# A change to a kernel

A Trainium2 kernel in Tile. Each change is traced through the code before it is run; then its result is given, and at the end why.

## The inputs

From the reference program:

~~~python
D_MODEL = 1024
BATCH = 1
SEQ = 1024
DEPTH = 1
CHUNK = 64
N_META = 16
Q_BLOCK = 128
D_CONV = 512
CONV_WIDTH = 31
N_HEADS = 8
QK_NOPE = 64
QK_ROPE = 32
V_HEAD = 64
D_ATTN = N_HEADS * V_HEAD
Q_LORA = 384
KV_LORA = 256
ROPE_THETA = 10000.0
D_MIX = D_CONV + D_ATTN
D_IN = 2 * D_CONV + Q_LORA + KV_LORA + QK_ROPE
D_FF = 2816
FFN_CONV_WIDTH = 3
EPS = 1e-6
NEG = -1e30
kernel_name = 'hymba_conformer_mla_convffn_block'
_first_inputs = setup_inputs
_narrow_inputs = setup_inputs
~~~

The reference program's inputs, by name, type and shape:

~~~text
x: float32 [1, 1024, 1024]
meta_tokens: float32 [16, 1024]
mix_norm_g: float32 [1, 1024]
w_in: float32 [1, 1024, 1696]
q_norm_g: float32 [1, 384]
w_uq: float32 [1, 384, 768]
kv_norm_g: float32 [1, 256]
w_ukv: float32 [1, 256, 1024]
conv_w: float32 [1, 31, 512]
conv_b: float32 [1, 512]
conv_ln_g: float32 [1, 512]
conv_ln_b: float32 [1, 512]
conv_out_g: float32 [1, 512]
attn_out_g: float32 [1, 512]
w_out: float32 [1, 1024, 1024]
ffn_norm_g: float32 [1, 1024]
w_ffn_up: float32 [1, 1024, 5632]
ffn_conv_w: float32 [1, 3, 5632]
ffn_conv_b: float32 [1, 5632]
w_ffn_down: float32 [1, 2816, 1024]
final_norm_g: float32 [1024]
~~~

## The kernel

This version passes the check below. Parts that the changes do not touch are left out, as marked.

~~~python
from contextlib import ExitStack
import numpy as np
import concourse.bass as bass
import concourse.tile as tile
from concourse import mybir
from concourse.masks import make_identity
from concourse._compat import with_exitstack
F32 = mybir.dt.float32
F32R = mybir.dt.float32r
I32 = mybir.dt.int32
AF = mybir.ActivationFunctionType
ALU = mybir.AluOpType
AX = mybir.AxisListType
PSUM = bass.MemoryType.PSUM
DRAM = bass.MemoryType.DRAM
P = 128
D = 1024
SEQ = 1024
NMETA = 16
T = NMETA + SEQ
TP = T + 16
Q0 = 14
NQ = T - Q0
CHUNK = 64
DC = 512
NTAP = 31
H = 8
DN = 64
DR = 32
DV = 64
QL = 384
KL = 256
FF = 2816
NFF = FF // P
EPS = 1e-6
NEG = -(2.0 ** 100)
SCALE = float((DN + DR) ** -0.5)
ROPE_THETA = 10000.0
NPAGES = 43
KT = [(0, 80)] + [(80 + 128 * i, 128) for i in range(7)] + [(976, 80)]
KG = [(0, 3), (3, 6), (6, 9)]
QT = [(16 + 128 * j, 128) for j in range(8)]
BLK = [(14, 336), (336, 720), (720, 1040)]
UNITS = [
    [(14, 336), (336, 720), (720, 1040)],
    [(80, 560), (560, 1040)],
    [(208, 620), (620, 1040)],
    [(336, 720), (720, 1040)],
    [(464, 720), (720, 1040)],
    [(592, 1040)],
    [(720, 1040)],
    [(848, 1040)],
    [(912, 1040)],
]
UCH = [(0, 342), (342, 684), (684, 1026)]
def mask_rows():
    pos = np.arange(TP)
    chunk = np.where(pos < NMETA, 0, 1 + (pos - NMETA) // CHUNK)
    real = pos < T
    qrows, krows = [], []
    for c in range(16):
        qrows.append(chunk == c)
        krows.append(chunk == c + 1)
    for qc, kc in (((3,), (4, 5)), ((9,), (10, 11)), ((14, 15), (16,))):
        qrows.append(np.isin(chunk, qc))
        krows.append(np.isin(chunk, kc))
    qm = np.where(np.array(qrows) & real, np.float32(NEG), np.float32(0)).astype(np.float32)
    km = (np.array(krows + [np.ones(TP, bool)]) & real).astype(np.float32)
    return qm, km
NMASK = 19
RM = DN + DR + NMASK
def rope_tables():
    inv_freq = (1.0 / (np.float32(ROPE_THETA) ** (np.arange(0, DR, 2, dtype=np.float32) / np.float32(DR)))).astype(np.float32)
    ang = np.arange(TP, dtype=np.float32)[:, None] * inv_freq[None, :]
    return np.cos(ang).astype(np.float32), np.sin(ang).astype(np.float32)
@with_exitstack
def block_kernel(ctx: ExitStack, tc: tile.TileContext, a: dict, out: bass.AP):
    nc = tc.nc
    V, S, G, PE, SY = nc.vector, nc.scalar, nc.gpsimd, nc.tensor, nc.sync
    cpool = ctx.enter_context(tc.tile_pool(name="consts", bufs=1))
    pages = ctx.enter_context(tc.tile_pool(name="pages", bufs=NPAGES))
    tiny = ctx.enter_context(tc.tile_pool(name="tiny", bufs=16))
    psum = ctx.enter_context(tc.tile_pool(name="psum", bufs=8, space=PSUM))
    dram = ctx.enter_context(tc.tile_pool(name="dram", bufs=1, space=DRAM))
    front = ExitStack()
    small = front.enter_context(tc.tile_pool(name="small", bufs=2))
    make = ExitStack()
    early = make.enter_context(tc.tile_pool(name="early", bufs=3))
    prob = []
    back = []
    cnt = [0]
    def nm(s):
        cnt[0] += 1
        return f"{s}_{cnt[0]}"
    def page(name, shape, dt=F32):
        return pages.tile(shape, dt, name=nm(name), tag="pg")
    def aux(name, shape, dt=F32):
        if not back:
            return page(name, shape, dt)
        return back[0].tile(shape, dt, name=nm(name), tag="aux")
    def halfpage(name, shape):
        return small.tile(shape, F32, name=nm(name), tag="half", bufs=1)
    def ea(name, tag, shape):
        return early.tile(shape, F32, name=nm(name), tag=tag)
    def pb(name, tag, shape, dt=F32):
        return prob[0].tile(shape, dt, name=nm(name), tag=tag, bufs=3 if tag == "p32" else 4)
    def ti(name, n=16):
        return tiny.tile([P, n], F32, name=nm(name), tag="ti")
    def bank(name):
        return psum.tile([P, 512], F32, name=nm(name), tag="b")
    def f(x):
        return x.bitcast(F32)
    ident = cpool.tile([P, P], F32, name="ident")
    make_identity(nc, ident)
    cosq = cpool.tile([P, 9, 16], F32, name="cosq")
    mixT = cpool.tile([P, 8], F32, name="mixT")
    sinq = cpool.tile([P, 9, 16], F32, name="sinq")
    krall = early.tile([P, 9, 2, 16], F32, name="krall", bufs=1)
    G.memset(krall, 0.0)
    latT = cpool.tile([P, 5], F32, name="latT")
    outT = cpool.tile([P, 8], F32, name="outT")
    convw = cpool.tile([P, 4, NTAP + 1], F32, name="convw")
    convc = cpool.tile([P, 4, 15], F32, name="convc")
    ffnw = cpool.tile([P, 2 * NFF, 4], F32, name="ffnw")
    def transpose(dst, src, n):
        PE.transpose(out=dst, in_=src, identity=ident[:n, :n])
    def mm3(ps, terms, first=True, last=True):
        n = len(terms)
        for i, (wh, wl, xh, xl) in enumerate(terms):
            PE.matmul(ps, lhsT=wh, rhs=xh, start=(first and i == 0), stop=False)
            PE.matmul(ps, lhsT=wh, rhs=xl, start=False, stop=False)
            PE.matmul(ps, lhsT=wl, rhs=xh, start=False, stop=(last and i == n - 1))
    def split_ps(hi, lo, ps):
        S.activation(hi, ps, AF.Copy)
        V.tensor_tensor(lo, ps, f(hi), ALU.subtract)
    epst = cpool.tile([P, 1], F32, name="epst")
    G.memset(epst, EPS)
    def rsqrt(r, ss, scale, w, n=P, eps=EPS, root=False, eng=V):
        v, t = ti("v", w)[:n], ti("t", w)[:n]
        if root:
            S.activation(t, ss, AF.Sqrt, scale=scale, bias=epst[:n])
            V.reciprocal(r, t)
        else:
            i = ti("i", w)[:n]
            V.tensor_scalar(v, ss, scale, eps, ALU.mult, ALU.add)
            V.tensor_scalar(i.bitcast(I32), v.bitcast(I32), 1, None, ALU.logical_shift_right)
            V.tensor_scalar(r.bitcast(I32), i.bitcast(I32), -1, 0x5F3759DF, ALU.mult, ALU.add)
        eng.tensor_scalar(v, ss, -0.5 * scale, -0.5 * eps, ALU.mult, ALU.add)
        for _ in range(1 if root else 3):
            if w == 1:
                V.scalar_tensor_tensor(t, r, r, v, ALU.mult, ALU.mult)
            else:
                eng.tensor_tensor(t, r, r, ALU.mult)
                eng.tensor_tensor(t, t, v, ALU.mult)
            if eng is V:
                V.scalar_tensor_tensor(r, t, 1.5, r, ALU.add, ALU.mult)
            else:
                eng.tensor_scalar(t, t, 1.5, None, ALU.add)
                eng.tensor_tensor(r, t, r, ALU.mult)
    w_in_k = a["w_in"].rearrange("(k p) c -> p k c", p=P)
    queue, ready = [], {}
    def want(key, src, shape):
        queue.append((key, src, shape))
    for m in range(4):
        want(("g", m), a["w_ag"][4 + m], [P, 8, P])
        want(("a", m), a["w_ag"][m], [P, 8, P])
    for k0 in (0, 3, 6):
        kk = min(3, 8 - k0)
        want(("kv", k0), w_in_k[:, k0:k0 + kk, 2 * DC + QL:], [P, kk, KL + DR])
    for k0 in (0, 2, 4, 6):
        want(("cq", k0), w_in_k[:, k0:k0 + 2, 2 * DC:2 * DC + QL], [P, 2, QL])
        want("uqr", a["w_uqr"].rearrange("(k p) c -> p k c", p=P), [P, 3, 256])
    uqn = a["w_uqn"].rearrange("(k p) c -> p k c", p=P)
    want(("uqn", 0), uqn[:, :, :256], [P, 3, 256])
    want("uk", a["w_uk"].rearrange("(k p) c -> p k c", p=P), [P, 2, 512])
    want(("uqn", 1), uqn[:, :, 256:], [P, 3, 256])
    want("uv", a["w_uv"].rearrange("(k p) c -> p k c", p=P), [P, 2, 512])
    for k in range(8):
        want(("out", k), a["w_out"][k * P:(k + 1) * P], [P, D])
    for i in range(NFF):
        want(("up", i), a["w_up"][i], [P, 8, P])
        want(("up", NFF + i), a["w_up"][NFF + i], [P, 8, P])
    for half in range(2):
        for k in range(NFF):
            want(("down", half, k), a["w_down"][k * P:(k + 1) * P], [P, D])
    at = {key: i for i, (key, _, _) in enumerate(queue)}
    loaded, issued, raws = [0], [0], {}
    def load(upto):
        while loaded[0] < min(upto, len(queue)):
            key, src, shape = queue[loaded[0]]
            loaded[0] += 1
            raws[key] = aux("raw", shape)
            SY.dma_start(out=raws[key], in_=src)
    def fetch(upto, eng=None):
        while issued[0] < min(upto, len(queue)):
            key, src, shape = queue[issued[0]]
            issued[0] += 1
            load(issued[0])
            raw = raws.pop(key)
            new = aux if key == ("up", 2 * NFF - 1) else page
            wh, wl = new("wh", shape, F32R), new("wl", shape, F32R)
            if key[0] == "out":
                V.tensor_scalar(raw, raw, outT[:, key[1]:key[1] + 1], None, ALU.mult)
            if eng is None:
                S.activation(wh, raw, AF.Copy)
            else:
                eng.tensor_copy(wh, raw)
            G.tensor_tensor(wl, raw, f(wh), ALU.subtract)
            ready[key] = (wh, wl)
    def weight(key, ahead=3):
        fetch(at[key] + 1 + ahead)
        return ready[key]
    def load_x(i):
        pos, n = KT[i]
        xt = page("xt", [P, D])
        if i == 0:
            SY.dma_start(out=xt[:NMETA], in_=a["meta_tokens"])
            SY.dma_start(out=xt[NMETA:80], in_=a["x"][0:64])
        elif i == 8:
            G.memset(xt[64:80], 0.0)
            SY.dma_start(out=xt[:64], in_=a["x"][960:1024])
        else:
            SY.dma_start(out=xt, in_=a["x"][pos - NMETA:pos - NMETA + n])
        return xt
    ACH = [(0, 336), (336, 720), (720, 1040)]
    accs = []
    def glu(m, c, u, ahead=3):
        gh, gl = weight(("g", m), ahead)
        ah, al = weight(("a", m), ahead)
        c0, c1 = ACH[c]
        w = c1 - c0
        pg_ = bank("pg")
        mm3(pg_[:, :w], [(gh[:, k], gl[:, k], nH[k][:, c0:c1], nL[k][:, c0:c1]) for k in range(8)])
        sg = ea("sg", "sg", [P, w])
        S.activation(sg, pg_[:, :w], AF.Sigmoid)
        pa = bank("pa")
        mm3(pa[:, :w], [(ah[:, k], al[:, k], nH[k][:, c0:c1], nL[k][:, c0:c1]) for k in range(8)])
        return V.tensor_tensor(u[:, 16 + c0:16 + c1], pa[:, :w], sg, ALU.mult).ins
    def glu_page():
        u = page("u", [P, TP])
        G.memset(u[:, :16], 0.0)
        return u
    def conv31(m, u):
        acc = page("acc", [P, NQ])
        accs.append(acc)
        n = NQ // 2
        even, odd = u[:, 0:TP:2], u[:, 1:TP:2]
        y0, y1 = acc[:, 0:NQ:2], acc[:, 1:NQ:2]
        d = halfpage("d", [P, TP // 2 - 1])
        V.tensor_scalar(y1, odd[:, 15:15 + n], convw[:, m, 30:31], convw[:, m, 31:32], ALU.mult, ALU.add)
        for k in range(15):
            V.scalar_tensor_tensor(y1, odd[:, k:k + n], convc[:, m, k:k + 1], y1, ALU.mult, ALU.add)
        V.tensor_tensor(d, even[:, 1:], odd[:, :TP // 2 - 1], ALU.subtract)
        V.tensor_tensor(even, even, odd, ALU.subtract)
        for k in range(16):
            V.scalar_tensor_tensor(y0, even[:, k:k + n], convw[:, m, 2 * k:2 * k + 1], y0 if k else y1, ALU.mult, ALU.add)
        for k in range(15):
            V.scalar_tensor_tensor(y1, d[:, k:k + n], convw[:, m, 2 * k + 1:2 * k + 2], y1, ALU.mult, ALU.add)
    nH, nL = [], []
    us = []
# ... lines 261 to 263 left out
    SY.dma_start(out=mixT, in_=a["mix_norm_gT"])
# ... lines 265 to 268 left out
    def stats_x(g):
        ss, xns = ti("ss", 3), []
        stats[g] = ss, xns
        if g == 2:
            G.memset(ss, 1.0)
        for j, i in enumerate(range(*KG[g])):
            n = KT[i][1]
            xn = page("xn", [P, D])
            xns.append(xn)
            S.activation(xn[:n], x_tiles[i][:n], AF.Square, accum_out=ss[:n, j:j + 1])
            yield
    stats = {}
    def norm_x(g):
        ss, xns = stats[g]
        r = ti("r", 3)
        rsqrt(r, ss, 1.0 / D, 3, root=(g == 1))
        for j, i in enumerate(range(*KG[g])):
            n = KT[i][1]
            V.tensor_scalar(xns[j][:n], x_tiles[i][:n], r[:n, j:j + 1], None, ALU.mult)
        return xns
    def norm_each(g):
        xns = []
        for i in range(*KG[g]):
            n = KT[i][1]
            xn, ss, r = page("xn", [P, D]), ti("ss", 1), ti("r", 1)
            S.activation(xn[:n], x_tiles[i][:n], AF.Square, accum_out=ss[:n])
            rsqrt(r[:n], ss[:n], 1.0 / D, 1, n, root=True)
            V.tensor_scalar(xn[:n], x_tiles[i][:n], r[:n], None, ALU.mult)
            xns.append(xn)
        return xns
# ... lines 299 to 321 left out
        for _ in stats_x(1):
# ... lines 323 to 326 left out
        for _ in range(2):
# ... lines 328 to 335 left out
    SY.dma_start(out=convw, in_=a["conv_wb"])
    SY.dma_start(out=cosq, in_=a["cos"].rearrange("(i p) c -> p i c", p=P))
    SY.dma_start(out=sinq, in_=a["sin"].rearrange("(i p) c -> p i c", p=P))
    SY.dma_start(out=latT, in_=a["lat_gT"])
    SY.dma_start(out=outT, in_=a["out_gT"])
    SY.dma_start(out=ffnw, in_=a["ffn_conv_wb"])
# ... lines 342 to 352 left out
    def glu3(c):
        if c == 0:
            us.append(glu_page())
        glu(3, c, us[-1])
        if c == 2:
            conv31(3, us[-1])
    def rope(dst, ps, i, n, g):
        ta = ea("ropea", "ta", [P, g, 2, 16])
        tb = ea("ropeb", "tb", [P, g, 2, 16])
        cb = cosq[:n, i, :].unsqueeze(1).unsqueeze(1).broadcast_to([n, g, 2, 16])
        sb = sinq[:n, i, :].unsqueeze(1).broadcast_to([n, g, 16])
        V.tensor_tensor(ta[:n], ps, cb, ALU.mult)
        V.tensor_tensor(tb[:n, :, 0, :], ps[:, :, 1, :], sb, ALU.mult)
        V.tensor_tensor(tb[:n, :, 1, :], ps[:, :, 0, :], sb, ALU.mult)
        G.tensor_tensor(dst[:, :, 0, :], ta[:n, :, 0, :], tb[:n, :, 0, :], ALU.subtract)
        G.tensor_tensor(dst[:, :, 1, :], ta[:n, :, 1, :], tb[:n, :, 1, :], ALU.add)
    class Latent:
        def __init__(self, name, width, step, extra):
            self.name, self.width, self.step, self.extra = name, width, step, extra
            self.tot = width + extra
            self.cH, self.cL = [], []
            self.work = {}
# ... lines 375 to 441 left out
    def rot_multiply(g, odd):
        rts = []
        wrh, wrl = weight("uqr", 4)
        for i in range(*KG[g]):
            pos, n = KT[i]
            ps = bank("pr")
            mm3(ps[:n, :256], [(cqH[k][:, pos:pos + n], cqL[k][:, pos:pos + n], wrh[:, k], wrl[:, k]) for k in range(3)])
            rt = ea("rt", "odd" if odd else "even", [P, 256])
            rope(rt[:n].rearrange("p (g x c) -> p g x c", g=H, x=2), ps[:n, :256].rearrange("p (g x c) -> p g x c", g=H, x=2), i, n, H)
            rts.append(rt)
        return rts
# ... lines 453 to 466 left out
    def rot(g, odd):
        rts[g] = rot_multiply(g, odd)
# ... lines 469 to 476 left out
    for i, step in enumerate(steps):
# ... lines 478 to 480 left out
    qmask_d = dram.tile([NMASK, TP], F32, name="qmask_d")
    kmask_d = dram.tile([NMASK + 1, TP], F32, name="kmask_d")
    SY.dma_start(out=qmask_d, in_=a["qmask"])
    SY.dma_start(out=kmask_d, in_=a["kmask"])
    qh_d = dram.tile([H, DN + DR, T], F32, name="qh_d")
    ql_d = dram.tile([H, DN + DR, T], F32, name="ql_d")
    kh_d = dram.tile([H, DN, TP], F32, name="kh_d")
    kl_d = dram.tile([H, DN, TP], F32, name="kl_d")
    krh_d = dram.tile([DR, TP], F32, name="krh_d")
    krl_d = dram.tile([DR, TP], F32, name="krl_d")
    SY.dma_start(out=krh_d, in_=f(kvH[2]))
    SY.dma_start(out=krl_d, in_=f(kvL[2]))
    mix_a_pages, mix_b_pages = {}, {}
    def mix_page(pages_, t, name):
        j = t // 2
        if j not in pages_:
            pages_[j] = page(name, [P, 2, DC] if t < 8 else [2, 1, DC])
        return pages_[j]
    def mixa(t):
        return mix_page(mix_a_pages, t, "mixa")[:P if t < 8 else 2, t % 2]
    def mixb(t):
        return mix_page(mix_b_pages, t, "mixb")[:P if t < 8 else 2, t % 2]
    first = []
# ... lines 504 to 517 left out
        SY.dma_start(out=f(kh)[DN:DN + DR], in_=krh_d)
        SY.dma_start(out=f(qh)[DN + DR:RM, Q0:T], in_=qmask_d[:, Q0:T])
        SY.dma_start(out=f(kh)[DN + DR:RM + 1], in_=kmask_d)
# ... lines 521 to 527 left out
        SY.dma_start(out=f(kl)[DN:], in_=krl_d)
        return qh, ql, kh, kl
    def spill_rotary():
        for h in range(2, H):
            q, r0 = h // 4, slice((h % 4) * DR, (h % 4 + 1) * DR)
            SY.dma_start(out=qh_d[h, DN:, Q0:T], in_=f(rqH[q])[r0, Q0:T])
            SY.dma_start(out=ql_d[h, DN:, Q0:T], in_=f(rqL[q])[r0, Q0:T])
    anchor = [None]
    def max_pass(tiles):
# ... lines 537 to 555 left out
        pt = bank("mt")
        PE.transpose(out=pt[:9, :P], in_=m, identity=ident)
        mr = small.tile([9, P], F32R, name=nm("mr"), tag="mr")
        S.activation(mr, pt[:9, :P], AF.Copy, scale=-1.0)
        SY.dma_start(out=f(qh)[RM:RM + 1, 16:T], in_=f(mr)[:8])
        shifts.append(SY.dma_start(out=f(qh)[RM:RM + 1, Q0:16], in_=f(mr)[8:9, :2]).ins)
    stream = [(h, i, c0, c1) for h in range(H) for i in range(9) for c0, c1 in UNITS[i]]
    LAST = (2, 5, 8)
    accb, oTs, probs = {}, {}, {}
    def score(u):
        h, i, c0, c1 = u
# ... lines 567 to 569 left out
        R = DN + DR
        ps = bank("st")
# ... lines 572 to 586 left out
    PLV = [4, 4, 4, 3, 3, 2, 2, 2]
    def weigh(u):
        h, i, c0, c1 = u
# ... lines 590 to 593 left out
        for b, (lo, hi) in enumerate(BLK):
# ... lines 595 to 604 left out
            if i == LAST[b]:
                if b == 0:
                    oTs[h] = page("oT", [DV + 1, TP])
                S.activation(oTs[h][:, lo:hi], accb[h, b][:DV + 1, :hi - lo], AF.Copy)
    def collect(h):
        oT = oTs.pop(h)
        for t0, t1 in ((0, 4), (4, 8), (8, 9)):
            pt = bank("ot")
            pv = pt.rearrange("p (t d) -> p t d", d=P)
            for t in range(t0, t1):
                q, n = (16 + 128 * t, P) if t < 8 else (Q0, 2)
                transpose(pv[:n, t - t0, :DV + 1], oT[:, q:q + n], DV + 1)
            n = P if t0 < 8 else 2
            rc = ti("rc", 4)
            V.reciprocal(rc[:n, :t1 - t0], pv[:n, :t1 - t0, DV])
            for t in range(t0, t1, 2):
                m = min(2, t1 - t)
                dst = mix_page(mix_b_pages, t, "mixb")[:n, :m, h * DV:(h + 1) * DV]
                V.tensor_tensor(dst, pv[:n, t - t0:t - t0 + m, :DV], rc[:n, t - t0:t - t0 + m].unsqueeze(2).broadcast_to([n, m, DV]), ALU.mult)
    def pair(pr):
        for kind in ((1, 0) if pr == 0 else (0, 1)):
            if kind == 0:
                wh, wl = weight(("uqn", pr // 2), 1)
                o = (pr % 2) * P
                terms = [(wh[:, k, o:o + P], wl[:, k, o:o + P], cqH[k], cqL[k]) for k in range(3)]
                chunks = [(14, 356), (356, 698), (698, 1040)]
            else:
                wh, wl = weight("uk", 1)
                o = pr * P
                terms = [(wh[:, k, o:o + P], wl[:, k, o:o + P], kvH[k], kvL[k]) for k in range(2)]
                chunks = [(0, 352), (352, 704), (704, 1056)]
            sh, sl = page("sh", [P, TP], F32R), page("sl", [P, TP], F32R)
            for c0, c1 in chunks:
                ps = bank("pq")
                mm3(ps[:, :c1 - c0], [(w0, w1, xh[:, c0:c1], xl[:, c0:c1]) for w0, w1, xh, xl in terms])
                split_ps(sh[:, c0:c1], sl[:, c0:c1], ps[:, :c1 - c0])
                yield
            if pr == 0:
                first.insert(0, (sh, sl))
            elif pr == 3:
                late.append((kind, sh, sl))
            else:
                spill(pr, kind, sh, sl)
    late, shifts = [], []
    def spill(pr, kind, sh, sl):
        for j in range(2):
            h, rows = 2 * pr + j, slice(j * DN, (j + 1) * DN)
            if kind == 0:
                SY.dma_start(out=qh_d[h, :DN, Q0:T], in_=f(sh)[rows, Q0:T])
                SY.dma_start(out=ql_d[h, :DN, Q0:T], in_=f(sl)[rows, Q0:T])
            else:
                SY.dma_start(out=kh_d[h], in_=f(sh)[rows])
                SY.dma_start(out=kl_d[h], in_=f(sl)[rows])
    order = [8, 0, 1, 2, 3, 4, 5, 6, 7]
    def conv_branch():
        lng = page("lng", [P, D])
        SY.dma_start(out=lng[:, :DC], in_=a["conv_ln_g"].partition_broadcast(P))
        SY.dma_start(out=lng[:, DC:], in_=a["conv_ln_b"].partition_broadcast(P))
        mv, rv = ti("mv", 18), ti("rv", 9)
        mvv = mv.rearrange("p (t c) -> p t c", c=2)
        G.memset(mv, 1.0)
        for t in order:
            q, n = (2 + 128 * t, P) if t < 8 else (0, 2)
            y = mixa(t)
            pt = bank("ut")
            for c in range(4):
                transpose(pt[:n, c * P:(c + 1) * P], accs[c][:, q:q + n], P)
            st = ti("st", 6)
            V.bn_stats(st[:n], pt[:n])
            V.bn_aggr(mvv[:n, t], st[:n])
            V.scalar_tensor_tensor(y, pt[:n], mvv[:n, t, 0:1], lng[:n, :DC], ALU.subtract, ALU.mult)
            yield
        rsqrt(rv, mvv[:, :, 1], 1.0, 9)
        yield
        for t in order:
            n = P if t < 8 else 2
            y = mixa(t)
            V.scalar_tensor_tensor(y, y, rv[:n, t:t + 1], lng[:n, DC:], ALU.mult, ALU.add)
            th = page("th", [P, DC])
            S.activation(th[:n], y, AF.Tanh, scale=0.5)
            V.scalar_tensor_tensor(y, th[:n], 1.0, y, ALU.add, ALU.mult)
            yield
    h_d = dram.tile([SEQ, D], F32, name="h_d")
    KP = [(0, 3), (3, 6), (6, 8)]
    n2H, n2L = [None] * 3, [None] * 3
    def mix_part(t, g, mH, mL):
        n = P if t < 8 else 2
        y = (mixb if g else mixa)(t)
        pt = bank("mt")
        pv = pt.rearrange("p (k c) -> p k c", c=P)
        for k in range(4):
            transpose(pv[:, k, :n], y[:, k * P:(k + 1) * P], n)
        ks = slice(4 * g, 4 * g + 4)
        if t == 8:
            split_ps(mH[:, ks, :n], mH[:, ks, LOW:LOW + n], pv[:, :, :n])
        else:
            split_ps(mH[:, ks], mL[:, ks], pv)
    mixes = {}
    LOW = 32
    ra, rb = ti("ra", 9), ti("rb", 9)
    def branch_norm(r, mix, eps):
        ss = ti("ss", 9)
        G.memset(ss, 1.0)
        for t in order:
            n = P if t < 8 else 2
            j = halfpage("junk", [P, DC])
            S.activation(j[:n], mix(t), AF.Square, accum_out=ss[:n, t:t + 1])
        rsqrt(r, ss, 1.0 / DC, 9, eps=eps)
    def mix_a(t):
        mH = page("mH", [P, 8, P], F32R)
        if t == 8:
            G.memset(f(mH), 0.0)
            mL = None
        else:
            mL = page("mL", [P, 8, P], F32R)
        mixes[t] = (mH, mL)
        mix_part(t, 0, mH, mL)
    def mix_b(t):
        mix_part(t, 1, *mixes[t])
    def up_row(m):
        return aux("row", [P, NQ])
    def up_mm(m, row, c):
        held = 18 + (m if m < NFF else m - NFF + 1) + 2 * (m < 2 * NFF - 1)
        wh, wl = weight(("up", m), max(m == NFF - 1, min(3, (NPAGES - held) // 2)))
        c0, c1 = UCH[c]
        ps = bank("up")
        mm3(ps[:, :342], [(wh[:, k], wl[:, k], n2H[c][k // 3][:, k % 3], n2L[c][k // 3][:, k % 3]) for k in range(8)])
        S.activation(row[:, c0:c1], ps[:, :342], AF.Copy)
    def up_all(m):
        row = up_row(m)
        for c in range(3):
            up_mm(m, row, c)
        return row
    def project(t, g):
        mH, mL = mixes[t]
        pss = [bank("po") for _ in range(2)]
        for hf in range(2):
            cs = slice(hf * 512, hf * 512 + 512)
            ws = [weight(("out", k), 0) for k in range(4 * g, 4 * g + 4)]
            if t < 8:
                mm3(pss[hf], [(mH[:, 4 * g + k], mL[:, 4 * g + k], wh[:, cs], wl[:, cs]) for k, (wh, wl) in enumerate(ws)])
            else:
                for k, w in enumerate(ws):
                    for j in range(2):
                        PE.matmul(pss[hf], lhsT=mH[:, 4 * g + k], rhs=w[j][:, cs], start=(k + j == 0), stop=(k == 3 and j == 1))
        return pss
    def residual(t):
        q, n = (2 + 128 * t, P) if t < 8 else (0, 2)
        ht = aux("ht", [P, D])
        if t < 8:
            SY.dma_start(out=ht, in_=a["x"][t * P:(t + 1) * P])
        else:
            SY.dma_start(out=ht[:2], in_=a["meta_tokens"][14:16])
        return t, q, n, ht
    def add_branch(t, q, n, ht, pss, r):
        for hf in range(2):
            cs = slice(hf * 512, hf * 512 + 512)
            V.scalar_tensor_tensor(ht[:n, cs], pss[hf][:n], r[:n, t:t + 1], ht[:n, cs], ALU.mult, ALU.add)
            if t == 8:
                lo = page("lo", [n, 512])
                S.activation(lo, pss[hf][LOW:LOW + n], AF.Copy)
                V.scalar_tensor_tensor(ht[:n, cs], lo, r[:n, t:t + 1], ht[:n, cs], ALU.mult, ALU.add)
    def ffn_norm(t, q, n, ht):
        if t < 8:
            SY.dma_start(out=h_d[t * P:(t + 1) * P], in_=ht)
        n2 = aux("n2", [P, D])
        ss, r = ti("ss", 1), ti("r", 1)
        S.activation(n2[:n], ht[:n], AF.Square, accum_out=ss[:n])
        rsqrt(r[:n], ss[:n], 1.0 / D, 1, n)
        V.scalar_tensor_tensor(n2[:n], ht[:n], r[:n], ffng[:n], ALU.mult, ALU.mult)
        return q, n, n2
    def spread(q, n, n2):
        for g, (k0, k1) in enumerate(KP):
            pt = bank("nt")
            pv = pt.rearrange("p (k c) -> p k c", c=P)
            for k in range(k0, k1):
                transpose(pv[:, k - k0, :n], n2[:n, k * P:(k + 1) * P], n)
            for c, (c0, c1) in enumerate(UCH):
                b0, b1 = max(c0, q), min(c1, q + n)
                if b0 >= b1:
                    continue
                if n2H[c] is None:
                    n2H[c], n2L[c] = [None] * 3, [None] * 3
                if n2H[c][g] is None:
                    n2H[c][g] = page("n2H", [P, k1 - k0, 342], F32R)
                    n2L[c][g] = page("n2L", [P, k1 - k0, 342], F32R)
                split_ps(n2H[c][g][:, :, b0 - c0:b1 - c0], n2L[c][g][:, :, b0 - c0:b1 - c0], pv[:, :k1 - k0, b0 - q:b1 - q])
    slots = {}
    for j, _ in enumerate(pair(0)):
        if j == 4:
            rot_transpose(2, rts[2])
    slots[0], slots[1] = load_head(0), load_head(1)
    spill_rotary()
    for _ in pair(1):
        pass
    fill = max_pass(slots[0])
    for pr in (2, 3):
        for j, _ in enumerate(pair(pr)):
            next(fill, None)
            if pr == 3 and j % 2 == 0:
                next(fill, None)
    wvh, wvl = weight("uv", 0)
    vH, vL = [], []
    for i in range(9):
        if i == 3:
            next(fill, None)
        pos, n = KT[i]
        j = i % 2
# ... lines 813 to 821 left out
        G.memset(f(l_)[:, j, :, DV:], 0.0)
        ps = bank("pv")
        mm3(ps[:n], [(kvH[k][:, pos:pos + n], kvL[k][:, pos:pos + n], wvh[:, k], wvl[:, k]) for k in range(2)])
        pv = ps[:n].rearrange("p (h d) -> p h d", h=H)
        split_ps(h_[:n, j, :, :DV], l_[:n, j, :, :DV], pv)
    for _ in fill:
        pass
    make.close()
    prob.append(front.enter_context(tc.tile_pool(name="prob", bufs=4)))
    LAG = 4
    side = conv_branch()
    SIDE = [10 + 3 * i for i in range(10)] + [40 + 4 * i for i in range(10)]
    fill = iter(())
    for g in range(len(stream) + LAG):
        if g < len(stream):
            u = stream[g]
            h = u[0]
            if g == 0 or stream[g - 1][0] != h:
                if g == 0:
                    with tc.issue_after(shifts[0]):
                        for kind, sh, sl in late:
                            spill(3, kind, sh, sl)
                        slots[2] = load_head(2)
                elif h + 2 < H:
                    slots[h + 2] = load_head(h + 2)
                fill = max_pass(slots[h + 1]) if h + 1 < H else iter(())
                if h >= 5:
                    fetch(at[("out", 0)] + (2, 5, 8)[h - 5], V)
            score(u)
            next(fill, None)
            next(fill, None)
            if g in SIDE:
                with tc.issue_after(anchor[0]):
                    next(side, None)
        if g >= LAG:
            u = stream[g - LAG]
            weigh(u)
            if g - LAG + 1 == len(stream):
                for _ in side:
                    pass
                front_half = []
                for t in (8, 0):
                    mix_a(t)
                    front_half.append((residual(t), project(t, 0)))
                branch_norm(ra, mixa, 4 * EPS)
            if g - LAG + 1 == len(stream) or stream[g - LAG + 1][0] != u[0]:
                slots.pop(u[0])
                collect(u[0])
    branch_norm(rb, mixb, EPS)
    front.close()
    back.append(ctx.enter_context(tc.tile_pool(name="aux", bufs=6)))
    ffng = page("ffng", [P, D])
    SY.dma_start(out=ffng, in_=a["ffn_norm_g"].partition_broadcast(P))
    mix_b(8)
    mix_b(0)
    prev = []
    for j, t in enumerate(order):
        if j == 7:
            fetch(at["up", 0] + 2)
        if j + 2 < 9:
            mix_a(order[j + 2])
            mix_b(order[j + 2])
        cur, pss = front_half.pop(0) if j < 2 else (residual(t), project(t, 0))
        add_branch(*cur, pss, ra)
        pss = project(t, 1)
        mixes.pop(t)
        add_branch(*cur, pss, rb)
        prev.append(cur)
        if len(prev) > 2:
            spread(*ffn_norm(*prev.pop(0)))
    while len(prev) > 1:
        spread(*ffn_norm(*prev.pop(0)))
    last = ffn_norm(*prev[0])
    rows = {0: up_row(0), NFF: up_row(NFF)}
    for m, c in ((0, 0), (0, 1), (NFF, 0)):
        up_mm(m, rows[m], c)
    spread(*last)
    for m, c in ((0, 2), (NFF, 1), (NFF, 2)):
        up_mm(m, rows[m], c)
    def conv3(m, row):
        tg = page("tg", [P, SEQ]) if m < NFF else aux("tv", [P, SEQ])
        V.tensor_scalar(tg, row[:, 2:2 + SEQ], ffnw[:, m, 2:3], ffnw[:, m, 3:4], ALU.mult, ALU.add)
        V.scalar_tensor_tensor(tg, row[:, 1:1 + SEQ], ffnw[:, m, 1:2], tg, ALU.mult, ALU.add)
        V.scalar_tensor_tensor(tg, row[:, 0:SEQ], ffnw[:, m, 0:1], tg, ALU.mult, ALU.add)
        return tg
    gated = []
    for i in range(NFF):
        tg = conv3(i, rows.get(i) or up_all(i))
        S.activation(tg, tg, AF.Silu)
        tv = conv3(NFF + i, rows.get(NFF + i) or up_all(NFF + i))
        V.tensor_tensor(tg, tg, tv, ALU.mult)
        gated.append(tg)
    fg = page("fg", [P, D])
    SY.dma_start(out=fg, in_=a["final_norm_g"].partition_broadcast(P))
    gps = {}
    def gate_split(half, k):
        gp = page("gp", [P, 2, 512], F32R)
        src = gated[k][:, half * 512:half * 512 + 512]
        S.activation(gp[:, 0], src, AF.Copy)
        V.tensor_tensor(gp[:, 1], src, f(gp)[:, 0], ALU.subtract)
        gps[half, k] = gp
    dsteps = [(half, k) for half in range(2) for k in range(NFF)]
    for s in dsteps[:2]:
        gate_split(*s)
    def down(ps, half, t, c0, c1, k0, k1, first, last):
        ts_ = slice(t * P, (t + 1) * P)
        terms = []
        for k in range(k0, k1):
            (wh, wl), gp = ready["down", half, k], gps[half, k]
            terms.append((gp[:, 0, ts_], gp[:, 1, ts_], wh[:, c0:c1], wl[:, c0:c1]))
        mm3(ps[:, :c1 - c0], terms, first, last)
    ENDK = 4
    for half in range(2):
        accd = [bank("pd") for _ in range(8)]
        hts = []
        for k in range(NFF):
            weight(("down", half, k), 2)
            s = half * NFF + k
            if s + 2 < len(dsteps):
                gate_split(*dsteps[s + 2])
            if k < NFF - ENDK:
                for t in range(4):
                    for hf in range(2):
                        ends = half == 1 and t == 3 and hf == 1 and k == NFF - ENDK - 1
                        down(accd[2 * t + hf], half, t, hf * 512, hf * 512 + 512, k, k + 1, k == 0, ends)
            if k >= NFF - 8 and k % 2 == 0:
                r0 = (half * 4 + len(hts)) * P
                ht = page("hr", [P, D])
                SY.dma_start(out=ht, in_=h_d[r0:r0 + P])
                hts.append(ht)
        for t in range(4):
            r0 = (half * 4 + t) * P
            ht, o = hts[t], page("o", [P, D])
            ss, r = ti("ss", 4), ti("r", 1)
            last = half == 1 and t == 3
            cuts = [(0, 512), (512, 768), (768, D)] if last else [(0, 512), (512, D)]
            if last:
                V.tensor_tensor(ht[:, 512:], accd[7], ht[:, 512:], ALU.add)
            for j, (c0, c1) in enumerate(cuts):
                own = last and j > 0
                ps = bank("pd") if own else accd[2 * t + j]
                down(ps, half, t, c0, c1, NFF - ENDK, NFF, own, True)
                V.tensor_tensor(ht[:, c0:c1], ps[:, :c1 - c0], ht[:, c0:c1], ALU.add)
                S.activation(o[:, c0:c1], ht[:, c0:c1], AF.Square, accum_out=ss[:, j:j + 1])
            for j in range(1, len(cuts)):
                V.tensor_tensor(ss[:, :1], ss[:, :1], ss[:, j:j + 1], ALU.add)
            rsqrt(r, ss[:, :1], 1.0 / D, 1, root=True)
            for c0 in (0, 512):
                cs = slice(c0, c0 + 512)
                V.scalar_tensor_tensor(o[:, cs], ht[:, cs], r, fg[:, cs], ALU.mult, ALU.mult)
                SY.dma_start(out=out[r0:r0 + P, cs], in_=o[:, cs])
def lay_out(i):
    c = np.ascontiguousarray
    g = {k: np.asarray(v) for k, v in i.items()}
    w_in = g["w_in"][0]
    r = {
        "x": c(g["x"][0]), "meta_tokens": c(g["meta_tokens"]), "w_in": c(w_in),
        "w_ag": c(w_in[:, :2 * DC].reshape(8, P, 8, P).transpose(2, 1, 0, 3)),
        "w_out": c(g["w_out"][0]), "w_down": c(g["w_ffn_down"][0]),
        "w_up": c(g["w_ffn_up"][0].reshape(8, P, 2 * NFF, P).transpose(2, 1, 0, 3)),
    }
    for n in ("conv_ln_g", "conv_ln_b", "ffn_norm_g"):
# ... lines 984 to 996 left out
    fw = np.concatenate([g["ffn_conv_w"][0], g["ffn_conv_b"]], axis=0)
    r["ffn_conv_wb"] = c(fw.reshape(4, 2 * NFF, P).transpose(2, 1, 0))
    cos, sin = rope_tables()
    ct, st = np.zeros((9, P, 16), np.float32), np.zeros((9, P, 16), np.float32)
# ... lines 1001 to 1005 left out
def kernel(**inputs):
    import concourse.bacc as bacc
    from concourse.bass_utils import run_bass_kernel_spmd
    arrays = lay_out(inputs)
    nc = bacc.Bacc("TRN2", target_bir_lowering=False, num_devices=1)
    aps = {k: nc.dram_tensor(k, v.shape, mybir.dt.from_np(v.dtype), kind="ExternalInput").ap() for k, v in arrays.items()}
    out = nc.dram_tensor("out", (SEQ, D), F32, kind="ExternalOutput").ap()
    with tile.TileContext(nc, schedule_with_timeline_sim=True) as tc:
        block_kernel(tc, aps, out)
    r = run_bass_kernel_spmd(nc, [arrays], core_ids=[0])
    return r.results[0]["out"].reshape(1, SEQ, D)
~~~

## The check

Each version is built for the chip and then run in the instruction-level simulator with its race detector on. The run must end, and the outputs must be finite and agree with the reference within bounds. A version can fail by a data race, a semaphore race, a deadlock, NaN or inf, wrong values, a read of memory that it has not written, or a refusal by the build. The simulator fills memory that was never written with NaN and refuses most reads of bytes that still belong to an earlier tile. Tile gives a tile its slot at its first write; tiles of one tag take their slots in the order in which the code first writes them, while other ready work may be reordered; a deadlock over slots is found when the kernel is built. The race detector takes semaphore waits and drains, with what follows from them, as order. Queue order serves between TensorE's matmuls and transposes, except in the row-tile case below; on another engine it does not order a compute instruction's write after an earlier compute instruction's read, whatever the distance. It also counts as data races, when nothing orders them, two engines on one PSUM bank and 32-partition quadrant, reads included; two matmuls from different row tiles of one tiling mode into one bank and quadrant; and two Pool instructions in which different Q7 cores both read or both write the same 16 partitions, the cores being counted from each operand's start partition. A wait on an engine's compute instruction covers its earlier compute instructions. Most reads of SBUF or PSUM bytes last written under another tensor's name are refused, padding included.

## Change 1, to the kernel above

~~~diff
--- before.py
+++ after.py
@@ -52,7 +52,8 @@
     [(848, 1040)],
     [(912, 1040)],
 ]
-UCH = [(0, 342), (342, 684), (684, 1026)]
+SCH = [(0, 258), (258, 514)]
+HALF = 514
 def mask_rows():
     pos = np.arange(TP)
     chunk = np.where(pos < NMETA, 0, 1 + (pos - NMETA) // CHUNK)
@@ -177,9 +178,6 @@
     want("uv", a["w_uv"].rearrange("(k p) c -> p k c", p=P), [P, 2, 512])
     for k in range(8):
         want(("out", k), a["w_out"][k * P:(k + 1) * P], [P, D])
-    for i in range(NFF):
-        want(("up", i), a["w_up"][i], [P, 8, P])
-        want(("up", NFF + i), a["w_up"][NFF + i], [P, 8, P])
     for half in range(2):
         for k in range(NFF):
             want(("down", half, k), a["w_down"][k * P:(k + 1) * P], [P, D])
@@ -197,8 +195,7 @@
             issued[0] += 1
             load(issued[0])
             raw = raws.pop(key)
-            new = aux if key == ("up", 2 * NFF - 1) else page
-            wh, wl = new("wh", shape, F32R), new("wl", shape, F32R)
+            wh, wl = page("wh", shape, F32R), page("wl", shape, F32R)
             if key[0] == "out":
                 V.tensor_scalar(raw, raw, outT[:, key[1]:key[1] + 1], None, ALU.mult)
             if eng is None:
@@ -685,20 +682,20 @@
             V.scalar_tensor_tensor(y, th[:n], 1.0, y, ALU.add, ALU.mult)
             yield
     h_d = dram.tile([SEQ, D], F32, name="h_d")
-    KP = [(0, 3), (3, 6), (6, 8)]
-    n2H, n2L = [None] * 3, [None] * 3
-    def mix_part(t, g, mH, mL):
+    def mix_part(t, g):
         n = P if t < 8 else 2
         y = (mixb if g else mixa)(t)
+        m = page("mx", [P, 2, 4, P], F32R)
+        mixes[t, g] = m
         pt = bank("mt")
         pv = pt.rearrange("p (k c) -> p k c", c=P)
         for k in range(4):
             transpose(pv[:, k, :n], y[:, k * P:(k + 1) * P], n)
-        ks = slice(4 * g, 4 * g + 4)
         if t == 8:
-            split_ps(mH[:, ks, :n], mH[:, ks, LOW:LOW + n], pv[:, :, :n])
+            G.memset(f(m)[:, 0], 0.0)
+            split_ps(m[:, 0, :, :n], m[:, 0, :, LOW:LOW + n], pv[:, :, :n])
         else:
-            split_ps(mH[:, ks], mL[:, ks], pv)
+            split_ps(m[:, 0], m[:, 1], pv)
     mixes = {}
     LOW = 32
     ra, rb = ti("ra", 9), ti("rb", 9)
@@ -710,43 +707,110 @@
             j = halfpage("junk", [P, DC])
             S.activation(j[:n], mix(t), AF.Square, accum_out=ss[:n, t:t + 1])
         rsqrt(r, ss, 1.0 / DC, 9, eps=eps)
-    def mix_a(t):
-        mH = page("mH", [P, 8, P], F32R)
-        if t == 8:
-            G.memset(f(mH), 0.0)
-            mL = None
-        else:
-            mL = page("mL", [P, 8, P], F32R)
-        mixes[t] = (mH, mL)
-        mix_part(t, 0, mH, mL)
-    def mix_b(t):
-        mix_part(t, 1, *mixes[t])
-    def up_row(m):
-        return aux("row", [P, NQ])
-    def up_mm(m, row, c):
-        held = 18 + (m if m < NFF else m - NFF + 1) + 2 * (m < 2 * NFF - 1)
-        wh, wl = weight(("up", m), max(m == NFF - 1, min(3, (NPAGES - held) // 2)))
-        c0, c1 = UCH[c]
-        ps = bank("up")
-        mm3(ps[:, :342], [(wh[:, k], wl[:, k], n2H[c][k // 3][:, k % 3], n2L[c][k // 3][:, k % 3]) for k in range(8)])
-        S.activation(row[:, c0:c1], ps[:, :342], AF.Copy)
-    def up_all(m):
-        row = up_row(m)
-        for c in range(3):
-            up_mm(m, row, c)
-        return row
+    xs, bf = {}, {}
+    zero = cpool.tile([P, 4, 2], F32, name="zero")
+    G.memset(zero, 0.0)
+    def operand(c, name):
+        if (c, name) not in xs:
+            w = SCH[c][1] - SCH[c][0]
+            xs[c, name] = page("x" + name + "h", [P, 4, w], F32R), page("x" + name + "l", [P, 4, w], F32R)
+        return xs[c, name]
+    def put(c, name, cols, src):
+        h, l = operand(c, name)
+        split_ps(h[:, :, cols], l[:, :, cols], src)
+    def spread_first(c, o, n, pvs):
+        cols = slice(o, o + n)
+        if c not in bf:
+            w = SCH[c][1] - SCH[c][0]
+            bf[c] = [page("bf", [P, 4, w]) for _ in range(2)]
+        for g, name in enumerate(("B11", "B21")):
+            put(c, name, cols, pvs[g])
+            S.activation(bf[c][g][:, :, cols], pvs[g], AF.Copy)
+    def spread_second(c, o, n, b12, b22):
+        cols = slice(o, o + n)
+        b11, b21 = (b[:, :, cols] for b in bf[c])
+        ta, tb = page("ta", [P, 2, 4, P]), page("tb", [P, 2, 4, P])
+        t1, t2, t3, t4 = (x[:, j, :, :n] for x in (ta, tb) for j in range(2))
+        V.tensor_tensor(t1, b12, b11, ALU.subtract)
+        V.tensor_tensor(t2, b22, t1, ALU.subtract)
+        put(c, "B22", cols, b22)
+        G.tensor_tensor(t3, t2, b11, ALU.subtract)
+        G.tensor_tensor(t4, b21, t2, ALU.subtract)
+        for name, x in (("T1", t1), ("T2", t2), ("T3", t3), ("T4", t4)):
+            put(c, name, cols, x)
+    def load_up(m):
+        raw = aux("raw", [P, 8, P])
+        SY.dma_start(out=raw, in_=a["w_up"][m])
+        return raw
+    def up_weights(i, raws_):
+        ra_, rb_ = raws_
+        a11, a12, a21, a22 = ra_[:, 0:4], ra_[:, 4:8], rb_[:, 0:4], rb_[:, 4:8]
+        sa, sb = page("sa", [P, 2, 4, P]), page("sb", [P, 2, 4, P])
+        s1, s2, s3, s4 = sa[:, 0], sa[:, 1], sb[:, 0], sb[:, 1]
+        W = {}
+        def make(name, src):
+            W[name] = page("uw", [P, 2, 4, P], F32R)
+            split_ps(W[name][:, 0], W[name][:, 1], src)
+        make("A11", a11)
+        yield W
+        V.tensor_tensor(s3, a11, a21, ALU.subtract)
+        make("S3", s3)
+        yield W
+        V.tensor_tensor(s1, a21, a22, ALU.add)
+        make("S1", s1)
+        yield W
+        V.tensor_tensor(s2, s1, a11, ALU.subtract)
+        make("S2", s2)
+        yield W
+        make("A12", a12)
+        yield W
+        make("A22", a22)
+        yield W
+        V.tensor_tensor(s4, a12, s2, ALU.subtract)
+        make("S4", s4)
+        yield W
+    def up_pair(W, rows, c, step):
+        w = SCH[c][1] - SCH[c][0]
+        o1 = SCH[c][0]
+        skip = 2 if c == 0 else 0
+        o2 = HALF + (0 if c == 0 else 256)
+        first, second = slice(o1, o1 + w), slice(o2, o2 + 256)
+        b1, b2, b3, b4 = (bank("up") for _ in range(4))
+        tmp = page("tmp", [P, 3, 258])
+        p1, u2, u3 = (tmp[:, j, :w] for j in range(3))
+        def product(ps, wn, xn, fresh):
+            (xh, xl), wt = xs[c, xn], W[wn]
+            for k in range(4):
+                for wj, x in ((0, xh), (0, xl), (1, xh)):
+                    PE.matmul(ps[:, :w], lhsT=wt[:, wj, k], rhs=x[:, k], start=(fresh and k == 0 and wj == 0 and x is xh),
+                              stop=(k == 3 and wj == 1), skip_group_check=True)
+            step()
+        product(b1, "A11", "B11", True)
+        S.activation(p1, b1[:, :w], AF.Copy)
+        product(b3, "S3", "T3", True)
+        product(b4, "S1", "T1", True)
+        product(b1, "S2", "T2", False)
+        S.activation(u2, b1[:, :w], AF.Copy)
+        V.tensor_tensor(u3, b3[:, :w], u2, ALU.add)
+        V.tensor_tensor(rows[1][:, second], b4[:, skip:w], u3[:, skip:], ALU.add)
+        product(b2, "A12", "B21", True)
+        V.tensor_tensor(rows[0][:, first], b2[:, :w], p1, ALU.add)
+        product(b3, "A22", "T4", False)
+        V.tensor_tensor(rows[1][:, first], b3[:, :w], u2, ALU.add)
+        product(b4, "S4", "B22", False)
+        V.tensor_tensor(rows[0][:, second], b4[:, skip:w], u2[:, skip:], ALU.add)
     def project(t, g):
-        mH, mL = mixes[t]
+        m = mixes.pop((t, g))
         pss = [bank("po") for _ in range(2)]
         for hf in range(2):
             cs = slice(hf * 512, hf * 512 + 512)
             ws = [weight(("out", k), 0) for k in range(4 * g, 4 * g + 4)]
             if t < 8:
-                mm3(pss[hf], [(mH[:, 4 * g + k], mL[:, 4 * g + k], wh[:, cs], wl[:, cs]) for k, (wh, wl) in enumerate(ws)])
+                mm3(pss[hf], [(m[:, 0, k], m[:, 1, k], wh[:, cs], wl[:, cs]) for k, (wh, wl) in enumerate(ws)])
             else:
                 for k, w in enumerate(ws):
                     for j in range(2):
-                        PE.matmul(pss[hf], lhsT=mH[:, 4 * g + k], rhs=w[j][:, cs], start=(k + j == 0), stop=(k == 3 and j == 1))
+                        PE.matmul(pss[hf], lhsT=m[:, 0, k], rhs=w[j][:, cs], start=(k + j == 0), stop=(k == 3 and j == 1))
         return pss
     def residual(t):
         q, n = (2 + 128 * t, P) if t < 8 else (0, 2)
@@ -772,23 +836,22 @@
         S.activation(n2[:n], ht[:n], AF.Square, accum_out=ss[:n])
         rsqrt(r[:n], ss[:n], 1.0 / D, 1, n)
         V.scalar_tensor_tensor(n2[:n], ht[:n], r[:n], ffng[:n], ALU.mult, ALU.mult)
-        return q, n, n2
-    def spread(q, n, n2):
-        for g, (k0, k1) in enumerate(KP):
-            pt = bank("nt")
-            pv = pt.rearrange("p (k c) -> p k c", c=P)
-            for k in range(k0, k1):
-                transpose(pv[:, k - k0, :n], n2[:n, k * P:(k + 1) * P], n)
-            for c, (c0, c1) in enumerate(UCH):
-                b0, b1 = max(c0, q), min(c1, q + n)
-                if b0 >= b1:
-                    continue
-                if n2H[c] is None:
-                    n2H[c], n2L[c] = [None] * 3, [None] * 3
-                if n2H[c][g] is None:
-                    n2H[c][g] = page("n2H", [P, k1 - k0, 342], F32R)
-                    n2L[c][g] = page("n2L", [P, k1 - k0, 342], F32R)
-                split_ps(n2H[c][g][:, :, b0 - c0:b1 - c0], n2L[c][g][:, :, b0 - c0:b1 - c0], pv[:, :k1 - k0, b0 - q:b1 - q])
+        return t, q, n, n2
+    def spread(t, q, n, n2):
+        pvs = []
+        for g in range(2):
+            pv = bank("nt").rearrange("p (k c) -> p k c", c=P)
+            for k in range(4):
+                transpose(pv[:, k, :n], n2[:n, (4 * g + k) * P:(4 * g + k + 1) * P], n)
+            pvs.append(pv[:, :, :n])
+        if t == 8:
+            spread_first(0, 0, n, pvs)
+        elif t < 4:
+            spread_first(t // 2, (2, 130, 0, 128)[t], n, pvs)
+        else:
+            spread_second((t - 4) // 2, (2, 130, 0, 128)[t - 4], n, *pvs)
+            if t == 4:
+                spread_second(0, 0, 2, zero, zero)
     slots = {}
     for j, _ in enumerate(pair(0)):
         if j == 4:
@@ -861,7 +924,7 @@
                     pass
                 front_half = []
                 for t in (8, 0):
-                    mix_a(t)
+                    mix_part(t, 0)
                     front_half.append((residual(t), project(t, 0)))
                 branch_norm(ra, mixa, 4 * EPS)
             if g - LAG + 1 == len(stream) or stream[g - LAG + 1][0] != u[0]:
@@ -872,51 +935,71 @@
     back.append(ctx.enter_context(tc.tile_pool(name="aux", bufs=6)))
     ffng = page("ffng", [P, D])
     SY.dma_start(out=ffng, in_=a["ffn_norm_g"].partition_broadcast(P))
-    mix_b(8)
-    mix_b(0)
-    prev = []
+    mix_part(8, 1)
+    mix_part(0, 1)
+    prev, firsts = [], {}
+    def first_branch(t):
+        cur, pss = front_half.pop(0) if front_half else (residual(t), project(t, 0))
+        add_branch(*cur, pss, ra)
+        firsts[t] = cur
+    raws_up = {}
+    done_a = 0
     for j, t in enumerate(order):
-        if j == 7:
-            fetch(at["up", 0] + 2)
+        while done_a < min(9, j + 3):
+            if done_a > 1:
+                mix_part(order[done_a], 0)
+            first_branch(order[done_a])
+            done_a += 1
         if j + 2 < 9:
-            mix_a(order[j + 2])
-            mix_b(order[j + 2])
-        cur, pss = front_half.pop(0) if j < 2 else (residual(t), project(t, 0))
-        add_branch(*cur, pss, ra)
-        pss = project(t, 1)
-        mixes.pop(t)
-        add_branch(*cur, pss, rb)
+            mix_part(order[j + 2], 1)
+        cur = firsts.pop(t)
+        add_branch(*cur, project(t, 1), rb)
         prev.append(cur)
-        if len(prev) > 2:
+        if len(prev) > 1:
             spread(*ffn_norm(*prev.pop(0)))
-    while len(prev) > 1:
+    raws_up[0] = load_up(0), load_up(NFF)
+    while prev:
         spread(*ffn_norm(*prev.pop(0)))
-    last = ffn_norm(*prev[0])
-    rows = {0: up_row(0), NFF: up_row(NFF)}
-    for m, c in ((0, 0), (0, 1), (NFF, 0)):
-        up_mm(m, rows[m], c)
-    spread(*last)
-    for m, c in ((0, 2), (NFF, 1), (NFF, 2)):
-        up_mm(m, rows[m], c)
     def conv3(m, row):
-        tg = page("tg", [P, SEQ]) if m < NFF else aux("tv", [P, SEQ])
-        V.tensor_scalar(tg, row[:, 2:2 + SEQ], ffnw[:, m, 2:3], ffnw[:, m, 3:4], ALU.mult, ALU.add)
+        tg = page("tg", [P, SEQ])
+        S.activation(tg, row[:, 2:2 + SEQ], AF.Identity, scale=ffnw[:, m, 2:3], bias=ffnw[:, m, 3:4])
         V.scalar_tensor_tensor(tg, row[:, 1:1 + SEQ], ffnw[:, m, 1:2], tg, ALU.mult, ALU.add)
         V.scalar_tensor_tensor(tg, row[:, 0:SEQ], ffnw[:, m, 0:1], tg, ALU.mult, ALU.add)
         return tg
-    gated = []
+    gated_d = dram.tile([NFF, P, SEQ], F32, name="gated_d")
+    def start_pair(i):
+        if i < NFF and i not in raws_up:
+            raws_up[i] = load_up(i), load_up(NFF + i)
+        return up_weights(i, raws_up.pop(i)) if i < NFF else iter(())
+    W = None
+    for W in start_pair(0):
+        pass
     for i in range(NFF):
-        tg = conv3(i, rows.get(i) or up_all(i))
+        ahead = start_pair(i + 1)
+        rows = [page("row", [P, NQ]) for _ in range(2)]
+        up_pair(W, rows, 0, lambda: None)
+        nxt = []
+        def step():
+            for w_ in ahead:
+                nxt.append(w_)
+                break
+        up_pair(W, rows, 1, step)
+        for w_ in ahead:
+            nxt.append(w_)
+        if nxt:
+            W = nxt[-1]
+        tg = conv3(i, rows[0])
         S.activation(tg, tg, AF.Silu)
-        tv = conv3(NFF + i, rows.get(NFF + i) or up_all(NFF + i))
+        tv = conv3(NFF + i, rows[1])
         V.tensor_tensor(tg, tg, tv, ALU.mult)
-        gated.append(tg)
+        SY.dma_start(out=gated_d[i], in_=tg)
     fg = page("fg", [P, D])
     SY.dma_start(out=fg, in_=a["final_norm_g"].partition_broadcast(P))
     gps = {}
     def gate_split(half, k):
         gp = page("gp", [P, 2, 512], F32R)
-        src = gated[k][:, half * 512:half * 512 + 512]
+        src = page("gt", [P, 512])
+        SY.dma_start(out=src, in_=gated_d[k][:, half * 512:half * 512 + 512])
         S.activation(gp[:, 0], src, AF.Copy)
         V.tensor_tensor(gp[:, 1], src, f(gp)[:, 0], ALU.subtract)
         gps[half, k] = gp
~~~

### Trace

1. The hunks in order.
 - `UCH` becomes `SCH` and `HALF`.
 - The "up" weights leave the queue, and `fetch` always uses `page`.
 - `mix_part` makes one "pg" tile `[P,2,4,P]` per (t, g).
 - New parts: `zero` (32 B, consts), `operand`/`put`, `spread_first`/`spread_second`, `up_weights`, and `up_pair` with four banks of tag "b".
 - `project` pops `mixes[t, g]`, and `spread` takes t.
 - The output loop runs the first branch ahead.
 - `conv3` starts on ScalarE.
 - Gated rows go through DRAM tile `gated_d`, and `gate_split` loads them back.

2. Columns. NQ = 1026.
 - First half: t=8 writes chunk 0 columns 0:2. t=0 and t=1 write 2:130 and 130:258. t=2 and t=3 write chunk 1, 0:128 and 128:256.
 - Second half: t=4 starts at q=514 and lands at 2:130, t=5 at 130:258, and t=6 and t=7 fill chunk 1.
 - Are chunk 0 columns 0:2 of B22 and T1..T4 unwritten? `spread_second(0, 0, 2, zero, zero)` writes them. It reads `bf[0]` columns 0:2, which t=8 wrote, and `zero`, which `G.memset(zero, 0.0)` filled.
 - Output: `first` is 0:258 then 258:514. `second` is 514:770 with `skip` 2, then 770:1026. Every row column is written once.

3. Is the algebra right? t1 = B12-B11, t2 = B22-B12+B11, t3 = t2-B11 = B22-B12, t4 = B21-t2. The weights are S1 = A21+A22, S2 = S1-A11, S3 = A11-A21, S4 = A12-S2.
 - b1 holds P1, then P1+S2T2, which is u2. C11 = A12B21 + p1.
 - b3 holds S3T3, and u3 = that + u2. C22 = S1T1 + u3.
 - b3 then adds A22·(B21-t2), and C21 = b3+u2. b4 adds S4B22, and C12 = b4+u2.
 - These are Winograd's seven products with T4's sign turned, so the plus is right. `a12` is `ra_[:, 4:8]`, K tiles 4..7, matching `pvs[1]`, which is B21 or B22.

4. PSUM bits. `product(b1, "S2", "T2", False)` has no start. Could it overwrite P1? The first product's start at k=0 set the bits of columns :w, and the group owns its whole bank. The Trainium skill's PSUM page says that a matmul without `first_mm` adds where the bit is set, that `last_mm` has no effect, and that a synchronised read mid-group is allowed. The matmul after `S.activation(p1, ...)` is a tracked write after read on one tile, so Tile orders PE after ScalarE. `x is xh` is true for two terms, but `wj == 0` leaves one start.

5. Operand rules. `V.tensor_tensor(t1, b12, b11)` and `(t2, b22, t1)` have one PSUM input each, and the second copy `bf` exists for that. The GpSimd subtractions take t2, b11 and b21, all SBUF. `V.tensor_tensor(u3, b3, u2)` and the row writes also have one PSUM input. Matmul width is 258 or 256, within 512. F32R operands come from `split_ps`. `AF.Identity` with `[P,1]` scale and bias is ordinary ACTIVATE use. No illegal operand here.

6. Page size. `[P,4,258]` takes 4128 B and the tag's maximum is `[P, TP]` = 4224 B, so the slot does not grow. `tmp` is 3096 B. Consts grow 32 B; the front total cannot be formed because `prob` tags are in left-out lines. Aux's largest tile drops from 4104 to 4096 B.

7. Slots in the output loop, 43 pages. Iteration j spreads `order[j-1]`, so t=4 is spread at j=6.
 - Out weights: 16. `ffng`: 1.
 - Chunk 0 operands: 4 + 10 = 14. Chunk 1 B11/B21: 4. `bf`: 4. `ta`, `tb`: 2.
 - `mixes[6, 1]` and `mixes[7, 1]`: 2.
 - The sum is 43. Does a mixa or mixb page remain? `mix_part(7, 0)` and `mix_part(7, 1)` come at the top of j=6, their last readers. `project(5, 1)` precedes the spread and frees its tile. The pages of ht 8 and 0 and `lo` are done.
 - The second `spread_second` takes a new ta and tb after the first pair has had its last reader. Exactly 43 fits.
 - At j=7 only `mixes[7, 1]` remains: 42. At j=8 the weights' last reader `project(7, 1)` precedes the spread of 6: 28 + 2 + 2 + 1 = 33.

8. Earlier trips: at j=5, 16+1+12, two mix tiles and two mixa/mixb pages give 33. At j=0 16+5+5+1+2 plus a few mix tiles fit.

9. Aux, 6 slots. At trip j ht for order j-1..j+2 and one n2 make 5. At the end ht7, two raws and n2 make 4 at most, with n2(6) 5. In the up loop two raws are live per pair.

10. Slots in the up loop. Operands 28. During chunk 1, `step()` runs after each product, so old W and new W hold seven together, as new A11 follows the last read of old A11. Add sa, sb, two rows and tmp: 28+7+2+2+1 = 40. With tg and tv after tmp goes: 28+7+2+2 = 39. Every awaited release depends on earlier code only. Closed.

11. Generator control. `for w_ in ahead: ... break` leaves the generator alive through `ahead`. Seven products take seven yields, and the drain loop ends it. `W = nxt[-1]` is the complete dict. For i=21, `start_pair(22)` is empty and W is not needed again.

12. Banks. `up_pair` uses 4 of 8, first written in order b1, b3, b4, b2, each released by the vector or scalar reads in the same call. `spread` holds two. `front_half` still holds four until `add_branch`, with the `mt` banks temporary.

13. `mix_part` at t=8: only `m[:, 0]` is read, and the memset covers it before `split_ps`. `m[:, 1]` is unread, so unwritten bytes are not touched.

14. DRAM round trip. `SY.dma_start(out=gated_d[i], in_=tg)` then the load in `gate_split`. The Trainium skill's DMA page says one queue does not order them. `gated_d` is a Tile DRAM tile like `h_d`, so its read-after-write dependency becomes a semaphore wait. The down phase drops 22 held pages and gains gt pages, so it shrinks.

15. Names. `UCH` and `KP` have no printed use left. `skip_group_check` is a matmul argument absent from the printed before-code; `score` and `weigh` are left out, so nothing is concluded. Winograd adds a few rounding steps over a three-term split, a small growth.

16. No fault found. The riskiest access is the 43-page peak at the spread of t=4, closed by `project(5, 1)` and the `mix_part` calls preceding it. Next is the restarted accumulation in b1/b3/b4, closed by `fresh` being True once per bank. Residual doubt is in tolerance and the builder. The forecast is a pass.

Verdict before the run: it passes the check (chance of passing: 83 in 100).

### Result

The version passed the check. It also gave the right result on a Trainium2 chip.

## Why change 1 passed

A near version deadlocked:

~~~text
DeadlockException: Deadlock detected!
Tile n2_1329_6067 (needed by I-6070, InstActivation from kernel.py::836) is waiting for a slot of tag 'aux' of pool 'aux' (bufs=6); all of that tag's slots are held by ht_1257_5593, ht_1262_5631, ht_1273_5703, ht_1282_5777, ht_1305_5891, ht_1322_6000.
If the tiles on a line above must be live at the same time, raise bufs= for their tag or give some of them another tag.
  line 1096, in kernel: with tile.TileContext(nc, schedule_with_timeline_sim=True) as tc:
~~~

From that version to this one:

~~~diff
--- before.py
+++ after.py
@@ -946,5 +946,5 @@
     done_a = 0
     for j, t in enumerate(order):
-        while done_a < min(9, j + 4):
+        while done_a < min(9, j + 3):
             if done_a > 1:
                 mix_part(order[done_a], 0)
@@ -956,5 +956,5 @@
         add_branch(*cur, project(t, 1), rb)
         prev.append(cur)
-        if len(prev) > 2:
+        if len(prev) > 1:
             spread(*ffn_norm(*prev.pop(0)))
     raws_up[0] = load_up(0), load_up(NFF)
~~~

The easiest place to break is tag `aux` of pool `aux`, with `bufs=6`. From order index 2 on, every `ht` comes from it. Those of t=8 and t=0 are pages, because `residual` ran before `back` was filled. `ffn_norm` also needs an `n2` slot while its own `ht` is still to be read.

Here `while done_a < min(9, j + 3)` and `if len(prev) > 1` leave the `ht` of order indices j-1 to j+2 live at the norm: four, plus `n2`, five of six slots.

The near version had `j + 4` and `len(prev) > 2`, so indices j-2 to j+3 are live. At j=3 one of them is the page of t=0, so five and `n2` fit. At j=4, indices 2 to 7 are all aux. The message shows that state: six `ht_` tiles hold the slots and `n2_1329_6067` waits. The norm that would release the oldest `ht` must first write `n2`, so the wait is circular. That slots come from a fixed set of `bufs` per tag, given at first write in code order, is the stated Tile rule; the message confirms the holders.

By this count either edit alone would leave five `ht` and one `n2`, exactly six; not run. The build's success settles the slots. The chip's right result comes from its own run.

The trace in hindsight. The forecast was right. Step 9 decided it: four `ht` and one `n2` make five of six, which the near version's message bears out.

Step 7 is false at "Out weights: 16." The weights for k 0 to 3 are last read in `project(7, 0)`, at the top of j=6, so eight pages are held. "Exactly 43 fits" should be 35, and "42" at j=7 should be 34. Step 16 repeats the error in "43-page peak".

Step 6 left the front total open because of left-out lines, and steps 15 and 16 left `skip_group_check`, the tolerance and the builder open. The pass settles all of these. The chip run also gave the right result for the accumulation reasoned in step 4.

To carry over. When a loop is changed to run one stage further ahead of another, count per trip the tiles of each tag still awaiting their last reader, add the scratch tile that this reader must itself write, and compare with `bufs`. Note which early tiles came from another pool, since they can hide the overrun for the first trips.
